# Two transformer-style blocks with mixers, cross-attention, feed-forward, convolution and differential attention

A Trainium2 kernel in Tile, and a series of changes to it. Each change is traced through the code, then its result is given.

The products with the large weight matrices run through one list, `units`: each unit loads a weight tile by DMA, splits it into a high and a low float32r part, and multiplies it with operands split the same way in `LH`. Three matmuls per product (two in the "lr" unit), accumulated in the `accp` PSUM tiles, stand for one fp32 product. Between units `run` calls `step`, which advances the Python generators in `tasks`: they compute norms, mixers, attention and transposes, and write the next operands into `LH`. `run` starts a unit only when its `LH` keys exist, and hands a finished accumulator to the unit's callback, directly or through `late`. Semaphores follow from the order in which reads and writes are traced, and the 30 `gpool` slots, the 8 PSUM tiles and the turn counts of the generators limit how far the work may overlap.

## The inputs

The reference program's inputs, by name, type and shape:

~~~text
x: float32 [1, 256, 2048]
mem: float32 [1, 256, 2048]
norm_g: float32 [1, 3, 2048]
w_in: float32 [1, 2048, 5152]
gla_gk_w: float32 [1, 2, 16, 256]
gla_gk_b: float32 [1, 2, 256]
gla_norm_g: float32 [1, 128]
hy_conv_w: float32 [1, 3, 1536]
hy_ffn_w1: float32 [1, 33, 64]
hy_ffn_b1: float32 [1, 64]
hy_ffn_w2: float32 [1, 64, 64]
hy_ffn_b2: float32 [1, 64]
hy_ffn_w3: float32 [1, 64, 2048]
hy_sin_freq: float32 [1, 64]
hy_decay: float32 [1, 2, 2, 512]
hy_skip: float32 [1, 2, 512]
sc_conv_w: float32 [1, 3, 512]
grp_norm_g: float32 [1, 3, 512]
w_out: float32 [1, 2048, 2048]
mem_norm_g: float32 [2048]
w_xq: float32 [1, 2048, 2048]
w_xkv: float32 [1, 2048, 4096]
w_xo: float32 [1, 2048, 2048]
w_gate_up: float32 [1, 2048, 11264]
w_down: float32 [1, 5632, 2048]
final_norm_g: float32 [2048]
a_norm_g_2: float32 [1, 2048]
a_w_in_2: float32 [1, 2048, 6144]
a_dw_w_2: float32 [1, 31, 2048]
a_dw_b_2: float32 [1, 2048]
a_ln_g_2: float32 [1, 2048]
a_ln_b_2: float32 [1, 2048]
a_w_out_2: float32 [1, 2048, 2048]
kv_norm_g_2: float32 [2048]
w_kv_2: float32 [2048, 4096]
k_norm_g_2: float32 [128]
b_norm_g_2: float32 [1, 2048]
b_w_in_2: float32 [1, 2048, 4096]
b_q_norm_g_2: float32 [1, 128]
b_lambda_2: float32 [1, 4, 128]
b_subln_g_2: float32 [1, 256]
b_w_out_2: float32 [1, 2048, 2048]
~~~

## The kernel

This version passes the check below. Parts that the changes do not touch are left out, as marked.

~~~python
import math
from contextlib import ExitStack
import numpy as np
import concourse.bass as bass
import concourse.tile as tile
from concourse import mybir
from concourse._compat import with_exitstack
F32 = mybir.dt.float32
R32 = mybir.dt.float32r
I32 = mybir.dt.int32
AF = mybir.ActivationFunctionType
ALU = mybir.AluOpType
AX = mybir.AxisListType
P = 128
D = 2048
S = 256
DFF = 5632
EPS = 1e-6
TAPS = 31
NARROW = 2
LAM_INIT = 0.8 - 0.6 * math.exp(-0.3 * (2 - 1))
NEG = -3.0e38
IN_CHUNKS = (("hv", 2080), ("hx1", 2592), ("hx2", 3104), ("qk", 0), ("v", 512), ("g", 1024),
             ("f", 1568), ("sc", 4128), ("sh", 4640), ("sb", 3616))
LR0 = 1536
VEC = (("n0", 16), ("n1", 16), ("n2", 16), ("mem", 16), ("fin", 16), ("an", 16), ("kvn", 16), ("bn", 16),
       ("dwb", 16), ("lng", 16), ("lnb", 16), ("glag", 1), ("grp", 12), ("hyw", 36), ("scw", 12),
       ("kng", 1), ("qng", 1), ("subg", 2), ("hb1", 1), ("hb2", 1), ("hfr", 1), ("dww", TAPS * 16))
VOFF = {}
_o = 0
for _n, _c in VEC:
    VOFF[_n] = _o
    _o += _c
NVEC = _o
@with_exitstack
def two_block_kernel(ctx: ExitStack, tc: tile.TileContext, io: dict):
    nc = tc.nc
    PS = bass.MemoryType.PSUM
    cpool = ctx.enter_context(tc.tile_pool(name="cpool", bufs=1))
    gpool = ctx.enter_context(tc.tile_pool(name="gpool", bufs=30))
    wpool = ctx.enter_context(tc.tile_pool(name="wpool", bufs=6))
    spool = ctx.enter_context(tc.tile_pool(name="spool", bufs=2))
    accp = ctx.enter_context(tc.tile_pool(name="accp", bufs=4, space=PS))
    auxp = ctx.enter_context(tc.tile_pool(name="auxp", bufs=4, space=PS))
    count = [0]
    def g(shape, dt=F32, name="g"):
        count[0] += 1
        return gpool.tile([P] + shape, dt, tag="g", name=f"{name}_{count[0]}")
    def small(shape, name, bufs=6):
        count[0] += 1
        return spool.tile([P] + shape, F32, tag=name, name=f"{name}_{count[0]}", bufs=bufs)
    def const(shape, name, dt=F32):
        return cpool.tile(shape, dt, tag=name, name=name)
    def act(out, in_, func=AF.Copy, **kw):
        nc.scalar.activation(out=out, in_=in_, func=func, **kw)
    def tt(out, a, b, op, eng=None):
        (eng or nc.vector).tensor_tensor(out=out, in0=a, in1=b, op=op)
    def stt(out, a, s, b, op0, op1):
        nc.vector.scalar_tensor_tensor(out=out, in0=a, scalar=s, in1=b, op0=op0, op1=op1)
    def ts(out, a, s1, op0, s2=None, op1=None):
        if op1 is None:
            nc.vector.tensor_scalar(out=out, in0=a, scalar1=s1, scalar2=None, op0=op0)
        else:
            nc.vector.tensor_scalar(out=out, in0=a, scalar1=s1, scalar2=s2, op0=op0, op1=op1)
    def mm(out, lhsT, rhs, start=True, stop=True):
        nc.tensor.matmul(out, lhsT=lhsT, rhs=rhs, start=start, stop=stop)
    def mm3(out, a, b, start=True, stop=True):
        mm(out, a[0], b[0], start, False)
        mm(out, a[0], b[1], False, False)
        mm(out, a[1], b[0], False, stop)
    def at_(pair, *idx):
        return tuple(x[idx] for x in pair)
    def tr(out, in_, n=P):
        nc.tensor.transpose(out, in_, ident[:n, :n])
    def rsqrt(out, t, name, pause=1):
        u = small(list(t.shape[1:]), "ru" + name)
        if pause:
            yield pause
        act(u, t, AF.Sqrt)
        if pause:
            yield pause
        nc.vector.reciprocal(out=out, in_=u)
        stt(u, out, -0.5, out, ALU.mult, ALU.mult)
        tt(u, u, t, ALU.mult)
        stt(out, u, 1.5, out, ALU.add, ALU.mult)
    def rstd(out, ss, n, name, pause=1):
        t = small(list(ss.shape[1:]), "rt" + name)
        ts(t, ss, 1.0 / n, ALU.mult, EPS, ALU.add)
        yield from rsqrt(out, t, name, pause)
    def sumsq(out, x):
        j = small([512], "junk", 1)
        act(j[:, : x.shape[-1]], x, AF.Square, accum_out=out)
# ... lines 93 to 104 left out
    def V(name, i=0, n=P):
        o = VOFF[name] + i
        return vec[:n, o : o + 1]
# ... lines 108 to 110 left out
    def spawn(gen, beside=False):
        tasks.append([gen, 0, beside])
    def take(n):
        while banks[0] < n:
            yield
        banks[0] -= n
        count[0] += 1
        return [auxp.tile([P, 512], F32, tag="aux", name=f"aux{count[0]}_{i}") for i in range(n)]
    def give(n):
        banks[0] += n
    def until(*names):
        while not all(n in done for n in names):
            yield
    def step():
        turns = 2 if "mixers" not in done else 3
        for t in list(tasks):
            if t[1] > 0:
                t[1] -= 1
                continue
            if t[2] and not turns:
                continue
            try:
                w = next(t[0])
                t[1] = (w or 1) - 1
                if w and t[2]:
                    turns -= 1
            except StopIteration:
                tasks.remove(t)
    LH = {}
    def transpose_chunk(ps, x):
        for b in range(2):
            pv = ps[b].rearrange("p (q t) -> p q t", q=2)
            for q in range(2):
                for t in range(2):
                    tr(pv[:, q, t * P : (t + 1) * P], x[:, t, (2 * b + q) * P : (2 * b + q + 1) * P])
    def split_from(name, j, srcs, gains=None):
        hi = g([4, S], R32, "hi")
        lo = g([4, S], R32, "lo")
        if gains is None:
            for b in range(2):
                h = hi[:, 2 * b : 2 * b + 2, :]
                act(h, srcs[b])
                tt(lo[:, 2 * b : 2 * b + 2, :], srcs[b], h.bitcast(F32), ALU.subtract)
        else:
            for k in range(4):
                src = srcs[k // 2][:, k % 2, :]
                act(hi[:, k, :], src, scale=gains[k])
                stt(lo[:, k, :], src, gains[k], hi[:, k, :].bitcast(F32), ALU.mult, ALU.subtract)
        LH[name, j] = (hi, lo)
    def parts_of(src, shape, name, gain=None, n=P):
        pair = g(shape, R32, name + "h"), g(shape, R32, name + "l")
        put_parts(pair, src, gain, n)
        return pair
    def put_parts(pair, src, gain=None, n=P):
        hi, lo = pair[0][:n], pair[1][:n]
        if gain is None:
            act(hi, src)
            tt(lo, src, hi.bitcast(F32), ALU.subtract)
        else:
            act(hi, src, scale=gain)
            stt(lo, src, gain, hi.bitcast(F32), ALU.mult, ALU.subtract)
    def halves(ps):
        return [p.rearrange("p (q t) -> p q t", q=2) for p in ps]
    def to_lhs(x, *targets):
        ps = yield from take(2)
        transpose_chunk(ps, x)
        for name, j, gains in targets:
            split_from(name, j, halves(ps), gains)
        give(2)
    units = []
    def chunk(lhs, w, kunits, done_cb, n=512):
        box = {}
        res = []
        for i, (j, u) in enumerate(kunits):
            res.append(dict(lhs=(lhs, j), w=w, u=u, box=box, first=i == 0, last=i == len(kunits) - 1,
                            cb=done_cb, n=n))
        return res
    def narrow(lhs, w, us, done_cb):
        box = {}
        return [dict(lhs=(lhs, 2 * i), w=w, u=u, box=box, first=i == 0, last=i == 1, cb=done_cb, n=256)
                for i, u in enumerate(us)]
    def pair_order(a, b):
        return a[:-1] + b[:-1] + a[-1:] + b[-1:]
    RAW, AHEAD = 3, 2
    MEMY = (0, 3)
    MIXY = 3
    HALVES = 2
    YPY, FNY, FDY = 1, 1, 1
    WARM, ROWS0 = 9, 2
    CONV_STEP, LAG1, LAG2 = 13, 2, 2
    split_at = [0]
    dma_at = [0]
    raws = {}
    parts = {}
    def emit_dma(i):
        u = units[i]
        if i == 0:
            raws[i] = first
            return
        if u["w"] == "lr":
            return
        t = wpool.tile([P, 4, 512], F32, tag="raw", name=f"raw{i}", bufs=RAW)
        n = 2 if i < HALVES else 4
        for k in range(0, 4, n):
            nc.sync.dma_start(out=t[:, k : k + n, :], in_=io[u["w"]][u["u"]][:, k : k + n, :])
        raws[i] = t
    def emit_split(h):
        i, hf = divmod(h, 2)
        u = units[i]
        if dma_at[0] <= i:
            emit_dma(i)
            dma_at[0] = i + 1
        if u["w"] == "lr":
            if hf == 0:
                lrw = g([16, 32], name="lrw")
                nc.gpsimd.dma_start(out=lrw, in_=io["lrw"])
                ab = g([16, 2, 32], R32, name="lrs")
                act(ab[:, :, 0, :], lrw)
                tt(ab[:, :, 1, :], lrw, ab[:, :, 0, :].bitcast(F32), ALU.subtract)
                parts[i, 0] = ab
            return
        src = raws[i][:, 2 * hf : 2 * hf + 2, :]
        a = wpool.tile([P, 2, 512], R32, tag="wh", name=f"wh{h}")
        b = wpool.tile([P, 2, 512], R32, tag="wl", name=f"wl{h}")
        parts[i, hf] = (a, b)
        if h == 0:
            for k in range(2):
                first_x(k)
                act(a[:, k, :], src[:, k, :])
                tt(b[:, k, :], src[:, k, :], a[:, k, :].bitcast(F32), ALU.subtract)
            return
        act(a, src)
        tt(b, src, a.bitcast(F32), ALU.subtract, u.get("eng"))
        if hf == 1:
            del raws[i]
    def ahead(h):
        h = min(h, 2 * len(units))
        while split_at[0] < h:
            emit_split(split_at[0])
            split_at[0] += 1
            i = split_at[0] // 2
            while dma_at[0] < min(i + RAW, len(units)):
                emit_dma(dma_at[0])
                dma_at[0] += 1
    def emit_mm(i, hf):
        u = units[i]
        box = u["box"]
        if u["first"] and hf == 0:
            box["ps"] = [accp.tile([P, 512], F32, tag="acc", name=f"acc{i}_{t}") for t in range(2)]
        ps = box["ps"]
        if u["w"] == "lr":
            if hf:
                return
            w = parts.pop((i, 0)).rearrange("p k a n -> p k (a n)")
            for k in range(16):
                for e, x in enumerate(LH["x", k // 4]):
                    mm(ps[0][:64, :S], w[:, k, :], x[:, k % 4, :], k + e == 0, k + e == 16)
            return
        wh, wl = parts.pop((i, hf))
        if u["n"] == 256:
            wh, wl = (w.rearrange("p k (a n) -> p (k a) n", a=2) for w in (wh, wl))
            ks = [(u["lhs"][1] + hf, q, q) for q in range(4)]
        else:
            ks = [(u["lhs"][1], 2 * hf + q, q) for q in range(2)]
        n = u["n"]
        for e, (j, k, q) in enumerate(ks):
            hi, lo = LH[u["lhs"][0], j]
            f = u["first"] and hf == 0 and e == 0
            l = u["last"] and hf == 1 and e == len(ks) - 1
            for t in range(2):
                o = ps[t][:, :n]
                a, b = hi[:, k, t * P : (t + 1) * P], lo[:, k, t * P : (t + 1) * P]
                mm(o, a, wh[:, q, :], f, False)
                mm(o, a, wl[:, q, :], False, False)
                mm(o, b, wh[:, q, :], False, l)
    def late(u):
        yield from until("r " + u["lhs"][0])
        u["cb"](u["box"]["ps"])
    def run():
        for i, u in enumerate(units):
            l, j = u["lhs"]
            keys = [(l, j)] if u["n"] == 512 else [(l, j), (l, j + 1)] if u["n"] == 256 else [(l, k) for k in range(4)]
            n = 0
            while not all(k in LH for k in keys):
                step()
                n += 1
                assert n < 200, (keys, u["w"], i, [t[0].__name__ for t in tasks])
            for hf in range(2):
                emit_mm(i, hf)
                ahead(int(2 * i + hf + 1 + 2 * AHEAD))
            if u["last"]:
                if l not in ("x", "mem") or "r " + l in done:
                    u["cb"](u["box"]["ps"])
                else:
                    spawn(late(u))
            step()
        n = 0
        while tasks:
            step()
            n += 1
            assert n < 500, [t[0].__name__ for t in tasks]
    def scaled(ps, rr, func=AF.Copy, name="ev", n=512):
        o = g([2, n], name=name)
        for t in range(2):
            act(o[:, t, :], ps[t][:, :n], func, scale=rr[:, t : t + 1])
        return o
    X = {}
    MIX = {}
    def load_chunk(src, c, name):
        o = g([2, 512], name=name)
        nc.gpsimd.dma_start(out=o, in_=io[src].rearrange("(t p) d -> p t d", p=P)[:, :, c * 512 : (c + 1) * 512])
        return o
    class Rows:
        def __init__(self, key, eng):
            self.key, self.eng, self.acc = key, eng, None
        def add(self, raw):
            act(raw, raw, AF.Square)
            if self.acc is None:
                self.acc = raw
            else:
                tt(self.acc, self.acc, raw, ALU.add, self.eng)
        def finish(self):
            acc, key = self.acc, self.key
            for n in (2, 1):
                tt(acc[:, 0:n, :], acc[:, 0:n, :], acc[:, n : 2 * n, :], ALU.add, self.eng)
            yield 1 if key == "x" else MEMY[1]
            (ps,) = yield from take(1)
            for t in range(2):
                mm(ps[:, t : t + 1], acc[:, 0, t * P : (t + 1) * P], ones)
            ss = small([2], "ss" + key, 1)
            nc.vector.tensor_copy(ss, ps[:, 0:2])
            give(1)
            yield from rstd(r[key], ss, D, key, 0 if key == "x" else 1)
            if key == "x":
                ts(r["qk"], r["x"], 0.125, ALU.mult)
            done.add("r " + key)
    def finish_stats(ss, out, n, key):
        s2 = small([2, 2], "s2" + key, 1)
        tt(s2, ss[:, 0:2, :], ss[:, 2:4, :], ALU.add)
        s1 = small([2], "s1" + key, 1)
        tt(s1, s2[:, 0, :], s2[:, 1, :], ALU.add)
        yield from rstd(out, s1, n, key)
    def load_rows(src, j, q=None):
        raw = g([4, S], name="raw" + src)
        (q or nc.gpsimd).dma_start(out=raw, in_=io[src][:, 4 * j : 4 * j + 4, :])
        return raw
    def operand(raw, name, gains, j):
        rv = raw.rearrange("p (a q) t -> p a q t", a=2)
        split_from(name, j, [rv[:, 0], rv[:, 1]], gains)
    def mem_operands():
        yield from until("in sc")
        rows = Rows("mem", nc.gpsimd)
        raws = [load_rows("memT", j) for j in range(2)]
        yield from until("in sh")
        for j in range(4):
            raw = raws.pop(0)
            operand(raw, "mem", [V("mem", 4 * j + k) for k in range(4)], j)
            yield 1
            rows.add(raw)
            if j < 2:
                raws.append(load_rows("memT", j + 2))
            if MEMY[0]:
                yield MEMY[0]
        yield from rows.finish()
    def mix_done(y, grp, gains):
        ss = small([2], "ssg%d" % grp, 1)
        for t in range(2):
            sumsq(ss[:, t : t + 1], y[:, t, :])
        yield 1
        rr = small([2], "rg%d" % grp, 1)
        yield from rstd(rr, ss, 512, "g%d" % grp)
        for t in range(2):
            act(y[:, t, :], y[:, t, :], scale=rr[:, t : t + 1])
        yield MIXY
        yield from to_lhs(y, ("mix", grp, gains))
    def short_conv(x, wname, wbase):
        ps = yield from take(2)
        transpose_chunk(ps, x)
        hv = halves(ps)
        y = g([4, S], name="scy")
        for k in range(4):
            w = [V(wname, (wbase + k) * 3 + j) for j in range(3)]
            src = hv[k // 2][:, k % 2, :]
            act(y[:, k, :], src, scale=w[1])
            stt(y[:, k, 1:S], src[:, 0 : S - 1], w[0], y[:, k, 1:S], ALU.mult, ALU.add)
            stt(y[:, k, 0 : S - 1], src[:, 1:S], w[2], y[:, k, 0 : S - 1], ALU.mult, ALU.add)
        give(2)
        yield 2
        ps = yield from take(2)
        for t in range(2):
            for k in range(4):
                tr(ps[t][:, k * P : (k + 1) * P], y[:, k, t * P : (t + 1) * P])
        return ps
    def hyena_short(i):
        n = ("hv", "hx1", "hx2")[i]
        yield 1
        ps = yield from short_conv(MIX.pop(n), "hyw", 4 * i)
        o = g([2, 512], name=n + "c")
        for t in range(2):
            act(o[:, t, :], ps[t])
        give(2)
        MIX[n + "c"] = o
        done.add(n + "c")
    def reduce_sin(out, x, n):
        k = g([S], name="sk")
        magic = 12582912.0
        ts(k[:n], x, 1.0 / (2 * math.pi), ALU.mult, magic, ALU.add)
        ts(k[:n], k[:n], magic, ALU.subtract)
        c1 = 6.28125
        c2 = float(np.float32(2 * math.pi - c1).view(np.uint32) & np.uint32(0xFFFFF000))
        c2 = float(np.array([int(c2)], np.uint32).view(np.float32)[0])
        c3 = 2 * math.pi - c1 - c2
        for c in (c1, c2, c3):
            stt(x, k[:n], -c, x, ALU.mult, ALU.add)
        lim = 3.1415925
        ts(x, x, lim, ALU.min, -lim, ALU.max)
        act(out, x, AF.Sin)
    def hyena_filter():
        def loaded(shape, name, src, n=P):
            raw = g(shape, name=name)
            nc.sync.dma_start(out=raw[:n], in_=src)
            yield 2
            return parts_of(raw[:n], shape, name, n=n)
        featT = g([S], name="featT")
        nc.sync.dma_start(out=featT[:33], in_=io["featT"])
        w3 = []
        for o in range(2):
            w3.append((yield from loaded([2, 512], "hyw3", io["hyw3"][:, o], 64)))
        hprev = None
        for layer in range(2):
            (ps,) = yield from take(1)
            if layer == 0:
                mm(ps[:64, :S], hyw1, featT[:33])
            else:
                mm(ps[:64, :S], hyw2, hprev[:64])
            x = g([S], name="sx")
            ts(x[:64], ps[:64, :S], V("hb1" if layer == 0 else "hb2", 0, 64), ALU.add, V("hfr", 0, 64), ALU.mult)
            give(1)
            h = g([S], name="sh")
# ... lines 450 to 453 left out
        fqs = g([2, 512], name="fq")
        fz = yield from loaded([2, 512], "fz", io["fz"])
        MIX["fz"] = fz
        for o in range(2):
            dec = g([2, 512], name="dec")
            nc.sync.dma_start(out=dec, in_=io["decay"][o : o + 1, :].partition_broadcast(P))
            sk = small([512], "skip", 1)
            nc.sync.dma_start(out=sk[0:1], in_=io["skip"][o : o + 1, :])
            yield 2
            act(dec, dec, AF.Abs)
            hh = [g([2, 512], name="hh%d" % d) for d in range(2)]
            for d in range(2):
                ps = yield from take(2)
                for t in range(2):
                    mm3(ps[t], at_(hp, slice(0, 64), slice(t * P, (t + 1) * P)), at_(w3[o], slice(0, 64), d))
                for t in range(2):
                    act(hh[d][:, t, :], dec[:, d, :], AF.Exp, scale=negt[:, t : t + 1])
                    tt(hh[d][:, t, :], ps[t], hh[d][:, t, :], ALU.mult)
                give(2)
                yield 1
            nc.vector.memset(hh[1][0:1, 0, :], 0.0)
            a = g([2, 512], name="fa")
            tt(a, hh[0], hh[1], ALU.add)
            tt(a[0:1, 0, :], a[0:1, 0, :], sk[0:1], ALU.add)
            tt(hh[1], hh[0], hh[1], ALU.subtract)
            ap = parts_of(a, [2, 512], "fa")
            yield 1
            dp = parts_of(hh[1], [2, 512], "fd")
            yield FDY
            fre = g([2, 512], name="fre")
            fp = g([2, 512], name="fp")
            fq = fqs[:, o, :]
            def freq(ps, c0, x):
                for k in range(2):
                    mm3(ps, at_(fz, slice(None), k, slice(c0, c0 + P)), at_(x, slice(None), k), k == 0, k == 1)
            for b in range(2):
                ps = yield from take(2)
                freq(ps[0], b * P, ap)
# ... lines 492 to 503 left out
            MIX["filt", o] = (fre, fp, fq)
            done.add("filt%d" % o)
            yield 1
            if o == 0:
                MIX["iz"] = yield from loaded([4, S], "iz", io["iz"])
                done.add("iz")
    def long_conv(z, o):
        fre, fp, fq = MIX.pop(("filt", o))
        fz = MIX["fz"]
        zp = parts_of(z, [2, 512], "z")
        yield from until("iz")
        iz = MIX["iz"]
        out = yield from take(2)
        yield 1
        for b in range(2):
            ps = yield from take(2)
            for q in range(2):
                for k in range(2):
                    mm3(ps[q], at_(fz, slice(None), k, slice(q * 256 + b * P, q * 256 + (b + 1) * P)),
                        at_(zp, slice(None), k), k == 0, k == 1)
            yr = g([2, 512], name="yraw")
            tmp = g([2, 512], name="ytmp")
            tt(yr[:, 0, :], ps[0], fre[:, b, :], ALU.mult)
            tt(yr[:, 1, :], ps[0], fp[:, b, :], ALU.mult)
            tt(tmp[:, 0, :], ps[1], fp[:, b, :], ALU.mult)
            tt(tmp[:, 1, :], ps[1], fq if b == 0 else fre[:, b, :], ALU.mult)
            give(2)
            tt(yr[:, 0, :], yr[:, 0, :], tmp[:, 0, :], ALU.subtract)
            tt(yr[:, 1, :], yr[:, 1, :], tmp[:, 1, :], ALU.add)
            yield 1
            yp = parts_of(yr, [2, 512], "yp")
            yield YPY
            for t in range(2):
                for q in range(2):
                    mm3(out[t], at_(iz, slice(None), 2 * q + b, slice(t * P, (t + 1) * P)), at_(yp, slice(None), q),
                        b + q == 0, b + q == 2)
        return out
    def hyena():
        yield from until("hvc", "hx1c", "filt0")
        ps = yield from long_conv(MIX.pop("hvc"), 0)
        x1 = MIX.pop("hx1c")
        for t in range(2):
            tt(x1[:, t, :], ps[t], x1[:, t, :], ALU.mult)
        give(2)
        yield from until("hx2c", "filt1")
        ps = yield from long_conv(x1, 1)
        x2 = MIX.pop("hx2c")
# ... lines 551 to 554 left out
        MIX.pop("iz")
        done.add("hyena")
        yield from mix_done(x2, 2, [V("grp", 4 + k) for k in range(4)])
    def gla():
        yield from until("gla in", "hyena")
        gl = g([8, P], name="gl")
        nc.sync.dma_start(out=gl, in_=io["gl"])
        gkw = g([2, 512], name="gkw")
        nc.sync.dma_start(out=gkw[:64, 0, :], in_=io["gkw"])
        nc.sync.dma_start(out=gkw[:, 1, :], in_=io["gkb"].partition_broadcast(P))
        yield 2
        glm, gmask = gl[:, 0:6], gl[:, 6:8]
        glr = g([6, P], R32, "glr")
        act(glr, glm)
        indr = small([2], "indr", 1).bitcast(R32)
        act(indr, ind)
        qk, v, sg, lr = (MIX.pop(k) for k in ("qk", "v", "g", "lr"))
# ... lines 572 to 576 left out
        for t in range(2):
            stt(gk[:, t, :], ps[t], r["x"][:, t : t + 1], gkw[:, 1, :], ALU.mult, ALU.add)
        give(2)
        yield 1
        stt(ab, gk, -1.0, gk, ALU.mult, ALU.min)
        yield 1
        act(ab, ab, AF.Exp)
        act(ab, ab, AF.Ln, bias=ones)
        yield 1
        stt(gk, gk, 0.0, ab, ALU.min, ALU.subtract)
        yield 1
        gp = parts_of(gk, [2, 512], "gkp")
# ... lines 589 to 603 left out
        k4 = qk[:, :, 256:512].rearrange("p t (h k) -> p t h k", h=4)
        def times(kind, src, t):
            ev = e[kind][:, t, :].rearrange("p (h d k) -> p h d k", h=4, d=2)
            tt(ev, ev, src[:, t].unsqueeze(2).to_broadcast([P, 4, 2, 64]), ALU.mult)
# ... lines 608 to 629 left out
        def S_(n):
            return st[n // 2][:, n % 2, :]
# ... lines 632 to 682 left out
        for t in range(2):
            (ps,) = yield from take(1)
            for h in range(4):
                hs = slice(h * P, (h + 1) * P)
                mm(ps[:, hs], sc[:, t, hs], v[:, t, hs], True, False)
                for c in range(2):
# ... lines 689 to 702 left out
    def fnet():
        fn = g([2, 512], name="fn")
        nc.sync.dma_start(out=fn, in_=io["fn"])
        cc = g([2, P], name="cc")
        nc.sync.dma_start(out=cc, in_=io["cc"])
        up = parts_of(MIX.pop("f"), [2, 512], "fu")
        yield 2
        fp = parts_of(fn, [2, 512], "fnp")
        ccp = parts_of(cc, [2, P], "ccp")
        yield FNY
        ab = [(g([2, 512], R32, "fnh"), g([2, 512], R32, "fnl")) for _ in range(2)]
        for gr in range(4):
            (ps,) = yield from take(1)
            for k in range(2):
                mm3(ps, at_(up, slice(None), k, slice(gr * P, (gr + 1) * P)), at_(fp, slice(None), k), k == 0, k == 1)
            put_parts(at_(ab[gr // 2], slice(None), gr % 2), ps)
            give(1)
            yield 1
        y = g([2, 512], name="yb")
        for t in range(2):
            (ps,) = yield from take(1)
            for gr in range(4):
                for q in range(2):
                    mm3(ps[:, gr * P : (gr + 1) * P],
                        at_(ab[gr // 2], slice(None), gr % 2, slice(q * 256 + t * P, q * 256 + (t + 1) * P)),
                        at_(ccp, slice(None), q), q == 0, q == 1)
            act(y[:, t, :], ps)
            give(1)
        yield 1
        yield from mix_done(y, 1, [V("grp", k) for k in range(4)])
    def shortconv():
# ... lines 734 to 739 left out
        give(2)
        yield from until("in sb")
        tt(y, y, MIX.pop("sb"), ALU.mult)
        yield 1
        yield from mix_done(y, 3, [V("grp", 8 + k) for k in range(4)])
    def in_done(name):
        def cb(ps):
            rx = r["x"]
            if name == "g":
                MIX[name] = scaled(ps, rx, AF.Silu, name)
                done.add("gla in")
            elif name == "qk":
                o = g([2, 512], name="qk")
                for t in range(2):
                    act(o[:, t, 0:256], ps[t][:, 0:256], scale=r["qk"][:, t : t + 1])
                    act(o[:, t, 256:512], ps[t][:, 256:512], scale=rx[:, t : t + 1])
                MIX[name] = o
            elif name == "lr":
# ... lines 758 to 778 left out
    KT, VM = {}, {}
    def key_done(h):
        def task(k):
            yield 1
            ps = yield from take(2)
            transpose_chunk(ps, k)
            o = g([4, S], name="KT")
            for b in range(2):
                act(o[:, 2 * b : 2 * b + 2, :], halves(ps)[b])
            give(2)
            KT[h] = o
        def cb(ps):
            spawn(task(scaled(ps, r["mem"], name="k")))
        return cb
    def val_done(h):
        def cb(ps):
            VM[h] = scaled(ps, r["mem"], name="VM")
        return cb
    for c in range(8):
        units += chunk("mem", "w_xkv", [(j, 4 * c + j) for j in range(4)], key_done(c) if c < 4 else val_done(c - 4))
    SSX = {}
    def residual(key, nxt, j):
        def task():
            yield 1
# ... lines 803 to 810 left out
        def cb(ps):
            if j == 0:
                SSX[key] = small([4, 2], "ss" + key, 1)
            for t in range(2):
                tt(X[j][:, t, :], X[j][:, t, :], ps[t], ALU.add)
            spawn(task())
        return cb
    def load_x():
        for c in range(4):
            X[c] = load_chunk("x", c, "X")
            yield 1
    def out_first(ps):
        pass
    MIXORD = (2, 1, 3, 0)
# ... lines 825 to 871 left out
    def q_done(h):
        def cb(ps):
            spawn(head(h, scaled(ps, r["qk"], name="q")))
        return cb
# ... lines 876 to 880 left out
    GU = {}
    def gate_done(j):
        def cb(ps):
            GU[j] = scaled(ps, r["f"], AF.Silu, "gate")
        return cb
    def up_done(j):
        def task():
            yield 1
            yield from to_lhs(GU.pop(j), ("act", j, None))
        def cb(ps):
            for t in range(2):
                stt(GU[j][:, t, :], ps[t], r["f"][:, t : t + 1], GU[j][:, t, :], ALU.mult, ALU.mult)
            spawn(task())
        return cb
    def gate_up(j):
        return (chunk("ff", "w_gate_up", [(k, 4 * j + k) for k in range(4)], gate_done(j))
                + chunk("ff", "w_gate_up", [(k, 4 * (11 + j) + k) for k in range(4)], up_done(j)))
    def add_only(c):
        def cb(ps):
            for t in range(2):
                tt(X[c][:, t, :], X[c][:, t, :], ps[t], ALU.add)
        return cb
# ... lines 903 to 928 left out
        def cb(ps):
            if c == 0:
                SSX["h3"] = small([4, 2], "ssh3", 1)
                SSX["h34"] = small([4, 2], "ssh34", 1)
            for t in range(2):
                tt(X[c][:, t, :], X[c][:, t, :], ps[t], ALU.add)
            spawn(task())
# ... lines 936 to 944 left out
    CV, ZT = {}, {}
    bst = small([2, 8, 6], "bst", 1)
    def a_done(c, n=512):
        def cb(ps):
            CV["a", c] = scaled(ps, r["h34"], name="a", n=n)
        return cb
    YQ = []
    conv_busy = [0]
    def conv_load(y, c0):
        (ps,) = yield from take(1)
        pv = ps.rearrange("p (q t) -> p q t", q=2)
        for q in range(2):
            for t in range(2):
                tr(pv[:, q, t * P : (t + 1) * P], y[:, t, c0 + q * P : c0 + (q + 1) * P])
        return pv
# ... lines 960 to 970 left out
    def conv():
        left = CONV_STEP
        for n in range(8):
            while not YQ:
                yield 1
                left = CONV_STEP
            c, half, pv = YQ[0]
            if half == 0:
                acc = g([4, S], name="cacc")
            for q in range(2):
                kb = 4 * c + 2 * half + q
                act(acc[:, 2 * half + q, :], pv[:, q, :], AF.Identity, scale=V("dww", kb * TAPS + TAPS - 1), bias=V("dwb", kb))
            for s in range(1, TAPS):
                for q in range(2):
                    if not left:
                        yield 1
                        left = CONV_STEP
                    kb = 4 * c + 2 * half + q
                    o = acc[:, 2 * half + q, s:S]
                    stt(o, pv[:, q, 0 : S - s], V("dww", kb * TAPS + TAPS - 1 - s), o, ALU.mult, ALU.add)
                    left -= 1
            YQ.pop(0)
            give(1)
            spawn(conv_back(c, half, acc))
# ... lines 995 to 1009 left out
    def b_done(c, n=512):
        def cb(ps):
            s = scaled(ps, r["h34"], AF.Sigmoid, "sig", n)
            a = CV.pop(("a", c))
            tt(a, a, s, ALU.mult)
            for i in range(n // 256):
                CV["y", c + i] = (a, 256 * i)
        return cb
    def z_done(c):
        def task(z):
            yield 1
            ps = yield from take(2)
            transpose_chunk(ps, z)
            o = g([4, S], name="zT")
            for b in range(2):
                act(o[:, 2 * b : 2 * b + 2, :], halves(ps)[b])
            give(2)
            ZT[c] = o
        def cb(ps):
            spawn(task(scaled(ps, r["h34"], AF.Silu, "z")))
        return cb
    def layer_norm():
        yield from until(*["conv%d" % c for c in range(8)])
        mv = small([2, 2], "mv", 1)
        for t in range(2):
            nc.vector.bn_aggr(out=mv[:, t, :], in_=bst[:, t])
        rr = small([2, 1], "rln", 1)
        yield from rstd(rr, mv[:, :, 1:2], 1, "ln", 0)
        xs = [CV.pop(("c", c)) for c in range(4)]
        for x in xs:
            for t in range(2):
                ts(x[:, t, :], x[:, t, :], mv[:, t, 0:1], ALU.subtract, rr[:, t, :], ALU.mult)
        prev = None
        for c in range(5):
            if c < 4:
                ps = yield from take(2)
                transpose_chunk(ps, xs[c])
                o = g([4, S], name="ln")
                for k in range(4):
                    act(o[:, k, :], halves(ps)[k // 2][:, k % 2, :], AF.Silu, scale=V("lng", 4 * c + k), bias=V("lnb", 4 * c + k))
                give(2)
                while c not in ZT:
                    yield 1
                tt(o, o, ZT.pop(c), ALU.mult)
            if prev is not None:
                ov = prev.rearrange("p (a q) t -> p a q t", a=2)
                split_from("ao", c - 1, [ov[:, 0], ov[:, 1]])
            prev = o
# ... lines 1058 to 1068 left out
    def kvb(j):
        return [("kv", j, [V("kvn", 4 * j + k) for k in range(4)]), ("b", j, [V("bn", 4 * j + k) for k in range(4)])]
    for c in range(4):
        units += chunk("ao", "a_w_out", [(j, 4 * c + j) for j in range(4)], residual("b", kvb, c))
    KB, VB, QB, OB = {}, {}, {}, {}
    def lam():
        bl = g([2, 2, P], name="bl")
        nc.gpsimd.dma_start(out=bl, in_=io["lam"].partition_broadcast(P))
        yield 1
        tt(bl[:, :, 0, :], bl[:, :, 0, :], bl[:, :, 1, :], ALU.mult)
        s = small([2], "lams", 1)
        nc.vector.tensor_reduce(out=s, in_=bl[:, :, 0, :], axis=AX.X, op=ALU.add)
        act(s, s, AF.Exp)
        tt(neglam, s[:, 1:2], s[:, 0:1], ALU.subtract)
        ts(neglam, neglam, LAM_INIT, ALU.subtract)
    def qk_done(c, into, gain, scale):
        def task(x):
            sq = g([2, 512], name="sq")
# ... lines 1087 to 1110 left out
        def cb(ps):
            spawn(task(scaled(ps, r["b"], name="qk")), True)
        return cb
    def vb_done(c):
        def cb(ps):
            VB[c] = scaled(ps, r["b"], name="VB")
        return cb
# ... lines 1118 to 1127 left out
    def diff_head(c, hh, q, k, v, o, left):
# ... lines 1129 to 1160 left out
        (ps,) = yield from take(1)
        vs = slice(hh * 256, hh * 256 + 256)
        for b, (o0, kb) in enumerate(((0, 0), (256, 0), (256, 1))):
            mm3(ps[:, o0 : o0 + 256], at_(d, slice(None), slice(b * P, (b + 1) * P)), at_(v, slice(None), kb, vs),
                b < 2, b != 1)
        act(o[:, :, vs], ps.rearrange("p (t d) -> p t d", t=2))
# ... lines 1167 to 1175 left out
        left[0] -= 1
        if not left[0]:
            OB[c] = o
    def zb_done(c):
        def task(z):
            while c not in OB:
                yield 1
            o = OB.pop(c)
            tt(o, o, z, ALU.mult)
            yield 1
            yield from to_lhs(o, ("bo", c, [V("subg", k % 2) for k in range(4)]))
        def cb(ps):
            spawn(task(scaled(ps, r["b"], AF.Silu, "zb")))
        return cb
    for c in range(4):
        units += chunk("kv", "w_kv", [(j, 4 * c + j) for j in range(4)], qk_done(c, KB, V("kng"), 1.0))
    for c in range(4):
        units += chunk("kv", "w_kv", [(j, 4 * (4 + c) + j) for j in range(4)], vb_done(c))
    for c in range(4):
        units += chunk("b", "b_w_in", [(j, 4 * c + j) for j in range(4)], qk_done(c, QB, V("qng"), P ** -0.5))
    for c in range(4):
        units += chunk("b", "b_w_in", [(j, 4 * (4 + c) + j) for j in range(4)], zb_done(c))
    def last_done(c):
        def cb(ps):
            ov = io["out"].rearrange("(t p) d -> p t d", p=P)
            for t in range(2):
                tt(X[c][:, t, :], X[c][:, t, :], ps[t], ALU.add)
                nc.sync.dma_start(out=ov[:, t, c * 512 : (c + 1) * 512], in_=X[c][:, t, :])
        return cb
    bo = [chunk("bo", "b_w_out", [(j, 4 * c + j) for j in range(4)], last_done(c)) for c in range(4)]
    units += pair_order(bo[0], bo[1]) + bo[2] + bo[3]
    def at(n, gen, beside=False):
        def later():
            yield n
            yield from gen
        spawn(later(), beside)
    with tc.manual_schedule():
        nc.vector.memset(ones, 1.0)
        act(neglam, ones)
        warm = small([512], "junk", 1)
        nc.vector.memset(warm, 0.0)
        wb = warm.bitcast(mybir.dt.bfloat16)[:, :512]
        wps = auxp.tile([P, 512], F32, tag="aux", name="warm")
        for _ in range(WARM):
            mm(wps, wb[:, :P], wb)
        n0 = VOFF["n0"]
        nc.gpsimd.dma_start(out=vec[:, n0 : n0 + 16], in_=io["vec"][:, n0 : n0 + 16])
        first = wpool.tile([P, 4, 512], F32, tag="raw", name="raw0", bufs=RAW)
        x0 = g([4, S], name="rawxT")
        LH["x", 0] = g([4, S], R32, "hi"), g([4, S], R32, "lo")
        def first_x(k):
            hi, lo = LH["x", 0]
            act(hi[:, k, :], x0[:, k, :], scale=V("n0", k))
            stt(lo[:, k, :], x0[:, k, :], V("n0", k), hi[:, k, :].bitcast(F32), ALU.mult, ALU.subtract)
        w0 = io["w_in"][0]
        for a, b in ((0, 1), (1, 2), (2, 4)):
            if a != 1:
                xs = slice(a, 2 * b if a == 0 else b)
                nc.sync.dma_start(out=x0[:, xs, :], in_=io["xT"][:, xs, :])
            nc.sync.dma_start(out=first[:, a:b, :], in_=w0[:, a:b, :])
        xr = [x0]
        for j in range(4):
            if j:
                xr.append(load_rows("xT", j, nc.sync))
            if j < RAW:
                emit_dma(j)
        dma_at[0] = RAW
        for j in range(4):
            if j:
                operand(xr[j], "x", [V("n0", 4 * j + k) for k in range(4)], j)
            ahead(min(2 * j + 1, int(1 + 2 * AHEAD)))
            if j == 0:
                first_x(2)
                first_x(3)
            ahead(min(2 * j + 2, int(1 + 2 * AHEAD)))
        def starts():
            nc.sync.dma_start(out=vec[:, n0 + 16 :], in_=io["vec"][:, n0 + 16 :])
            for t, n in ((ident, "ident"), (negt, "negt"), (ind, "ind"), (hyw1, "hyw1"), (hyw2, "hyw2")):
                nc.sync.dma_start(out=t, in_=io[n])
            rows = Rows("x", nc.vector)
            yield ROWS0
            for j in range(4):
                rows.add(xr[j])
                if j == 1:
                    yield 1
            yield from rows.finish()
            tt(ga, vec[:, VOFF["fin"] : VOFF["fin"] + 16], vec[:, VOFF["an"] : VOFF["an"] + 16], ALU.mult)
        spawn(starts())
        at(2, hyena_filter(), True)
        spawn(hyena(), True)
        spawn(gla(), True)
        spawn(mem_operands())
        at(64, load_x())
        at(100, lam())
        spawn(conv_feed())
        spawn(conv())
        spawn(layer_norm())
        run()
def _units(w, cols=None):
    k, n = w.shape
    return np.ascontiguousarray(
        w.reshape(k // 512, 4, P, n // 512, 512).transpose(3, 0, 2, 1, 4)).reshape(-1, P, 4, 512)
def _col(v):
    return v.reshape(-1, P).T
def _constants():
    f = np.float64
    c = {"ident": np.eye(P)}
    pos = np.arange(S, dtype=np.float32)
# ... lines 1284 to 1315 left out
def _arrays(inp):
    a = {k: np.asarray(v) for k, v in inp.items()}
    o = {}
    x, mem = a["x"][0], a["mem"][0]
    o["x"], o["mem"] = x, mem
    for n, v in (("xT", x), ("memT", mem)):
        o[n] = np.ascontiguousarray(v.T.reshape(16, P, S).transpose(1, 0, 2))
    w = a["w_in"][0]
    o["w_in"] = _units(np.concatenate([w[:, c : c + 512] for _, c in IN_CHUNKS], 1))
    o["lrw"] = np.ascontiguousarray(w[:, LR0 : LR0 + 32].reshape(16, P, 32).transpose(1, 0, 2))
    for n, v in (("w_xkv", a["w_xkv"][0]), ("w_out", a["w_out"][0]), ("w_xq", a["w_xq"][0]), ("w_xo", a["w_xo"][0]),
# ... lines 1327 to 1334 left out
    def put(name, v):
        vec[: v.shape[0], VOFF[name] : VOFF[name] + v.shape[1]] = v
# ... lines 1337 to 1365 left out
def kernel(**inputs):
# ... lines 1367 to 1370 left out
    io = {n: nc.dram_tensor(f"in_{n}_dram", v.shape, mybir.dt.from_np(v.dtype), kind="ExternalInput").ap()
          for n, v in arrays.items()}
    io["out"] = nc.dram_tensor("out_0_dram", (S, D), F32, kind="ExternalOutput").ap()
# ... lines 1374 to 1378 left out
~~~

## The check

Each version is built for the chip and then run in the instruction-level simulator with its race detector on. The run must end, and the outputs must be finite and agree with the reference within bounds. A version can fail by a data race (a PSUM bank conflict among them), a semaphore race, a deadlock, NaN or inf, wrong values, a read of memory that it has not written, or a refusal by the build. The simulator fills memory that was never written with NaN and refuses most reads of bytes that still belong to an earlier tile. Tile gives a tile its slot at its first write; tiles of one tag take their slots in the order in which the code first writes them, while other ready work may be reordered; a deadlock over slots is found when the kernel is built.

## Change 1, to the kernel above

~~~diff
--- before.py
+++ after.py
@@ -299,7 +299,7 @@
                 emit_mm(i, hf)
                 ahead(int(2 * i + hf + 1 + 2 * AHEAD))
             if u["last"]:
-                if l not in ("x", "mem") or "r " + l in done:
+                if "r x" in done:
                     u["cb"](u["box"]["ps"])
                 else:
                     spawn(late(u))
@@ -308,6 +308,8 @@
         while tasks:
             step()
             n += 1
+            if stop is not None and n > 60:
+                break
             assert n < 500, [t[0].__name__ for t in tasks]
     def scaled(ps, rr, func=AF.Copy, name="ev", n=512):
         o = g([2, n], name=name)
~~~

The change makes `run` call a finished unit's callback directly whenever "r x" is in `done`, whatever operand the unit uses, and adds an early exit on `stop` to the final task loop. Two things are to be checked: whether `r["mem"]` is written before the callbacks from `key_done` and `val_done` read it, and whether `stop` is bound to a value where `run` evaluates it.

`r["mem"]` is written by `nc.vector.reciprocal(out=out, in_=u)`, reached from `rows.finish()` in `mem_operands`. Call the turn that passes `until("in sh")` turn 0. `operand` runs in turns 0 to 3, the row sums close in turn 4, `MEMY[1]` is 3, and `rsqrt` pauses twice, so the reciprocal is traced in turn 9.

`run` waits only for `LH` keys and gives one `step()` per unit. In `IN_CHUNKS` only "sb" follows "sh": its four units and the first three "mem" units give turns 1 to 7, and the one "lr" unit, whose place is not printed, could add at most one more. After the fourth, "r x" is long in `done`, so `key_done(0)` calls `scaled(ps, r["mem"], name="k")` at once. That `act` takes `scale=rr[:, t : t + 1]` from bytes no earlier instruction has written, and no dependency can hold it back.

`stop` has no binding in the printed signature, which is a second fault. It is looked up only inside `while tasks:` after the last unit. `last_done` spawns nothing, and the tasks feeding operands have ended by then, so the body is not entered. The break is at `r["mem"]`.

Verdict: it reads memory that it has not written, or goes out of bounds.

Result: the version read memory that it had not written, or went out of bounds.

~~~text
RuntimeError: Attempt to read data for sbuf tensor r_mem_83 (id: 16) accessed memory that's uninitialized
~~~

## Change 2, to the kernel above

This one passes the check and is taken as given; a later change starts from it.

~~~diff
--- before.py
+++ after.py
@@ -33,7 +33,7 @@
     _o += _c
 NVEC = _o
 @with_exitstack
-def two_block_kernel(ctx: ExitStack, tc: tile.TileContext, io: dict):
+def two_block_kernel(ctx: ExitStack, tc: tile.TileContext, io: dict, dbg=None, stop=None):
     nc = tc.nc
     PS = bass.MemoryType.PSUM
     cpool = ctx.enter_context(tc.tile_pool(name="cpool", bufs=1))
@@ -195,7 +195,7 @@
     MEMY = (0, 3)
     MIXY = 3
     HALVES = 2
-    YPY, FNY, FDY = 1, 1, 1
+    YPY, FNY, FDY = 2, 1, 1
     WARM, ROWS0 = 9, 2
     CONV_STEP, LAG1, LAG2 = 13, 2, 2
     split_at = [0]
@@ -308,6 +308,8 @@
         while tasks:
             step()
             n += 1
+            if stop is not None and n > 60:
+                break
             assert n < 500, [t[0].__name__ for t in tasks]
     def scaled(ps, rr, func=AF.Copy, name="ev", n=512):
         o = g([2, n], name=name)
@@ -1209,6 +1211,8 @@
             yield n
             yield from gen
         spawn(later(), beside)
+    if stop is not None:
+        del units[stop:]
     with tc.manual_schedule():
         nc.vector.memset(ones, 1.0)
         act(neglam, ones)
@@ -1271,6 +1275,8 @@
         spawn(conv())
         spawn(layer_norm())
         run()
+        if dbg is not None:
+            dbg(locals())
 def _units(w, cols=None):
     k, n = w.shape
     return np.ascontiguousarray(
~~~

## Change 3, to the kernel above

~~~diff
--- before.py
+++ after.py
@@ -210,9 +210,7 @@
         if u["w"] == "lr":
             return
         t = wpool.tile([P, 4, 512], F32, tag="raw", name=f"raw{i}", bufs=RAW)
-        n = 2 if i < HALVES else 4
-        for k in range(0, 4, n):
-            nc.sync.dma_start(out=t[:, k : k + n, :], in_=io[u["w"]][u["u"]][:, k : k + n, :])
+        nc.sync.dma_start(out=t, in_=io[u["w"]][u["u"]])
         raws[i] = t
     def emit_split(h):
         i, hf = divmod(h, 2)
@@ -232,15 +230,9 @@
         src = raws[i][:, 2 * hf : 2 * hf + 2, :]
         a = wpool.tile([P, 2, 512], R32, tag="wh", name=f"wh{h}")
         b = wpool.tile([P, 2, 512], R32, tag="wl", name=f"wl{h}")
-        parts[i, hf] = (a, b)
-        if h == 0:
-            for k in range(2):
-                first_x(k)
-                act(a[:, k, :], src[:, k, :])
-                tt(b[:, k, :], src[:, k, :], a[:, k, :].bitcast(F32), ALU.subtract)
-            return
         act(a, src)
         tt(b, src, a.bitcast(F32), ALU.subtract, u.get("eng"))
+        parts[i, hf] = (a, b)
         if hf == 1:
             del raws[i]
     def ahead(h):
~~~

The change loads each weight tile in `emit_dma` with one transfer and removes the `h == 0` branch of `emit_split`, so the first half is split like the others. Two things are to be checked: whether the split of half 0 reads only parts of `first` that its separate transfers have filled, and whether all four slices of `LH["x", 0]` are written before `emit_mm` reads them.

`first` is filled by three transfers: slice 0, slice 1, and slices 2 to 3. For half 0 `src` covers slices 0 and 1, so `act(a, src)` now reads both together. Both transfers are traced before `ahead` traces that read, and it depends on each of them. The first place holds, and the one-piece load in `emit_dma` moves the same bytes.

`LH["x", 0]` is bound to two fresh tiles. The start loop skips `operand` at `j == 0` through `if j:`, so only `first_x` fills this pair. Its calls were `first_x(k)` for `k` in `range(2)`, inside the removed branch, and `first_x(2)` and `first_x(3)`. After the diff, slices 0 and 1 of `hi` and `lo` have no writer.

The key exists in `LH`, so `run` does not wait. `emit_mm(0, 0)` builds `ks` with `k` equal to 0 and 1, and its first matmul takes slice 0 of `hi` as stationary operand. The kernel wrote nothing there, so the product is meaningless on a chip too.

Verdict: it reads memory that it has not written, or goes out of bounds.

Result: the version read memory that it had not written, or went out of bounds.

~~~text
RuntimeError: Attempt to read data for sbuf tensor hi_4_109 (id: 26) accessed memory that's uninitialized
~~~

## Change 4, on top of change 2

This one passes the check and is taken as given; later changes start from it.

~~~diff
--- before.py
+++ after.py
@@ -192,11 +192,8 @@
     def pair_order(a, b):
         return a[:-1] + b[:-1] + a[-1:] + b[-1:]
     RAW, AHEAD = 3, 2
-    MEMY = (0, 3)
-    MIXY = 3
-    HALVES = 2
-    YPY, FNY, FDY = 2, 1, 1
-    WARM, ROWS0 = 9, 2
+    MEMY = (1, 1)
+    WARM, ROWS0 = 14, 2
     CONV_STEP, LAG1, LAG2 = 13, 2, 2
     split_at = [0]
     dma_at = [0]
@@ -205,14 +202,15 @@
     def emit_dma(i):
         u = units[i]
         if i == 0:
-            raws[i] = first
+            t = wpool.tile([P, 4, 512], F32, tag="raw", name="raw0", bufs=RAW)
+            for h in range(2):
+                nc.sync.dma_start(out=t[:, 2 * h : 2 * h + 2, :], in_=io[u["w"]][u["u"]][:, 2 * h : 2 * h + 2, :])
+            raws[i] = t
             return
         if u["w"] == "lr":
             return
         t = wpool.tile([P, 4, 512], F32, tag="raw", name=f"raw{i}", bufs=RAW)
-        n = 2 if i < HALVES else 4
-        for k in range(0, 4, n):
-            nc.sync.dma_start(out=t[:, k : k + n, :], in_=io[u["w"]][u["u"]][:, k : k + n, :])
+        nc.sync.dma_start(out=t, in_=io[u["w"]][u["u"]])
         raws[i] = t
     def emit_split(h):
         i, hf = divmod(h, 2)
@@ -232,15 +230,9 @@
         src = raws[i][:, 2 * hf : 2 * hf + 2, :]
         a = wpool.tile([P, 2, 512], R32, tag="wh", name=f"wh{h}")
         b = wpool.tile([P, 2, 512], R32, tag="wl", name=f"wl{h}")
-        parts[i, hf] = (a, b)
-        if h == 0:
-            for k in range(2):
-                first_x(k)
-                act(a[:, k, :], src[:, k, :])
-                tt(b[:, k, :], src[:, k, :], a[:, k, :].bitcast(F32), ALU.subtract)
-            return
         act(a, src)
         tt(b, src, a.bitcast(F32), ALU.subtract, u.get("eng"))
+        parts[i, hf] = (a, b)
         if hf == 1:
             del raws[i]
     def ahead(h):
@@ -367,12 +359,10 @@
         for j in range(4):
             raw = raws.pop(0)
             operand(raw, "mem", [V("mem", 4 * j + k) for k in range(4)], j)
-            yield 1
             rows.add(raw)
             if j < 2:
                 raws.append(load_rows("memT", j + 2))
-            if MEMY[0]:
-                yield MEMY[0]
+            yield MEMY[0]
         yield from rows.finish()
     def mix_done(y, grp, gains):
         ss = small([2], "ssg%d" % grp, 1)
@@ -383,7 +373,7 @@
         yield from rstd(rr, ss, 512, "g%d" % grp)
         for t in range(2):
             act(y[:, t, :], y[:, t, :], scale=rr[:, t : t + 1])
-        yield MIXY
+        yield 1
         yield from to_lhs(y, ("mix", grp, gains))
     def short_conv(x, wname, wbase):
         ps = yield from take(2)
@@ -481,7 +471,7 @@
             ap = parts_of(a, [2, 512], "fa")
             yield 1
             dp = parts_of(hh[1], [2, 512], "fd")
-            yield FDY
+            yield 1
             fre = g([2, 512], name="fre")
             fp = g([2, 512], name="fp")
             fq = fqs[:, o, :]
@@ -534,7 +524,7 @@
             tt(yr[:, 1, :], yr[:, 1, :], tmp[:, 1, :], ALU.add)
             yield 1
             yp = parts_of(yr, [2, 512], "yp")
-            yield YPY
+            yield 1
             for t in range(2):
                 for q in range(2):
                     mm3(out[t], at_(iz, slice(None), 2 * q + b, slice(t * P, (t + 1) * P)), at_(yp, slice(None), q),
@@ -711,7 +701,7 @@
         yield 2
         fp = parts_of(fn, [2, 512], "fnp")
         ccp = parts_of(cc, [2, P], "ccp")
-        yield FNY
+        yield 1
         ab = [(g([2, 512], R32, "fnh"), g([2, 512], R32, "fnl")) for _ in range(2)]
         for gr in range(4):
             (ps,) = yield from take(1)
@@ -1223,34 +1213,15 @@
         for _ in range(WARM):
             mm(wps, wb[:, :P], wb)
         n0 = VOFF["n0"]
-        nc.gpsimd.dma_start(out=vec[:, n0 : n0 + 16], in_=io["vec"][:, n0 : n0 + 16])
-        first = wpool.tile([P, 4, 512], F32, tag="raw", name="raw0", bufs=RAW)
-        x0 = g([4, S], name="rawxT")
-        LH["x", 0] = g([4, S], R32, "hi"), g([4, S], R32, "lo")
-        def first_x(k):
-            hi, lo = LH["x", 0]
-            act(hi[:, k, :], x0[:, k, :], scale=V("n0", k))
-            stt(lo[:, k, :], x0[:, k, :], V("n0", k), hi[:, k, :].bitcast(F32), ALU.mult, ALU.subtract)
-        w0 = io["w_in"][0]
-        for a, b in ((0, 1), (1, 2), (2, 4)):
-            if a != 1:
-                xs = slice(a, 2 * b if a == 0 else b)
-                nc.sync.dma_start(out=x0[:, xs, :], in_=io["xT"][:, xs, :])
-            nc.sync.dma_start(out=first[:, a:b, :], in_=w0[:, a:b, :])
-        xr = [x0]
+        nc.sync.dma_start(out=vec[:, n0 : n0 + 16], in_=io["vec"][:, n0 : n0 + 16])
+        xr = []
         for j in range(4):
-            if j:
-                xr.append(load_rows("xT", j, nc.sync))
+            xr.append(load_rows("xT", j, nc.sync))
             if j < RAW:
                 emit_dma(j)
         dma_at[0] = RAW
         for j in range(4):
-            if j:
-                operand(xr[j], "x", [V("n0", 4 * j + k) for k in range(4)], j)
-            ahead(min(2 * j + 1, int(1 + 2 * AHEAD)))
-            if j == 0:
-                first_x(2)
-                first_x(3)
+            operand(xr[j], "x", [V("n0", 4 * j + k) for k in range(4)], j)
             ahead(min(2 * j + 2, int(1 + 2 * AHEAD)))
         def starts():
             nc.sync.dma_start(out=vec[:, n0 + 16 :], in_=io["vec"][:, n0 + 16 :])
~~~

## Change 5, on top of change 4

~~~diff
--- before.py
+++ after.py
@@ -192,7 +192,6 @@
     def pair_order(a, b):
         return a[:-1] + b[:-1] + a[-1:] + b[-1:]
     RAW, AHEAD = 3, 2
-    MEMY = (1, 1)
     WARM, ROWS0 = 14, 2
     CONV_STEP, LAG1, LAG2 = 13, 2, 2
     split_at = [0]
@@ -276,7 +275,7 @@
                 mm(o, a, wl[:, q, :], False, False)
                 mm(o, b, wh[:, q, :], False, l)
     def late(u):
-        yield from until("r " + u["lhs"][0])
+        yield from until("r x")
         u["cb"](u["box"]["ps"])
     def run():
         for i, u in enumerate(units):
@@ -291,7 +290,7 @@
                 emit_mm(i, hf)
                 ahead(int(2 * i + hf + 1 + 2 * AHEAD))
             if u["last"]:
-                if l not in ("x", "mem") or "r " + l in done:
+                if "r x" in done:
                     u["cb"](u["box"]["ps"])
                 else:
                     spawn(late(u))
@@ -327,7 +326,7 @@
             acc, key = self.acc, self.key
             for n in (2, 1):
                 tt(acc[:, 0:n, :], acc[:, 0:n, :], acc[:, n : 2 * n, :], ALU.add, self.eng)
-            yield 1 if key == "x" else MEMY[1]
+            yield 1
             (ps,) = yield from take(1)
             for t in range(2):
                 mm(ps[:, t : t + 1], acc[:, 0, t * P : (t + 1) * P], ones)
@@ -337,7 +336,7 @@
             yield from rstd(r[key], ss, D, key, 0 if key == "x" else 1)
             if key == "x":
                 ts(r["qk"], r["x"], 0.125, ALU.mult)
-            done.add("r " + key)
+                done.add("r x")
     def finish_stats(ss, out, n, key):
         s2 = small([2, 2], "s2" + key, 1)
         tt(s2, ss[:, 0:2, :], ss[:, 2:4, :], ALU.add)
@@ -362,7 +361,7 @@
             rows.add(raw)
             if j < 2:
                 raws.append(load_rows("memT", j + 2))
-            yield MEMY[0]
+            yield 1
         yield from rows.finish()
     def mix_done(y, grp, gains):
         ss = small([2], "ssg%d" % grp, 1)
@@ -1213,15 +1212,34 @@
         for _ in range(WARM):
             mm(wps, wb[:, :P], wb)
         n0 = VOFF["n0"]
-        nc.sync.dma_start(out=vec[:, n0 : n0 + 16], in_=io["vec"][:, n0 : n0 + 16])
-        xr = []
+        nc.gpsimd.dma_start(out=vec[:, n0 : n0 + 16], in_=io["vec"][:, n0 : n0 + 16])
+        first = wpool.tile([P, 4, 512], F32, tag="raw", name="raw0", bufs=RAW)
+        x0 = g([4, S], name="rawxT")
+        LH["x", 0] = g([4, S], R32, "hi"), g([4, S], R32, "lo")
+        def first_x(k):
+            hi, lo = LH["x", 0]
+            act(hi[:, k, :], x0[:, k, :], scale=V("n0", k))
+            stt(lo[:, k, :], x0[:, k, :], V("n0", k), hi[:, k, :].bitcast(F32), ALU.mult, ALU.subtract)
+        w0 = io["w_in"][0]
+        for a, b in ((0, 1), (1, 2), (2, 4)):
+            if a != 1:
+                xs = slice(a, 2 * b if a == 0 else b)
+                nc.sync.dma_start(out=x0[:, xs, :], in_=io["xT"][:, xs, :])
+            nc.sync.dma_start(out=first[:, a:b, :], in_=w0[:, a:b, :])
+        xr = [x0]
         for j in range(4):
-            xr.append(load_rows("xT", j, nc.sync))
+            if j:
+                xr.append(load_rows("xT", j, nc.sync))
             if j < RAW:
                 emit_dma(j)
         dma_at[0] = RAW
         for j in range(4):
-            operand(xr[j], "x", [V("n0", 4 * j + k) for k in range(4)], j)
+            if j:
+                operand(xr[j], "x", [V("n0", 4 * j + k) for k in range(4)], j)
+            ahead(min(2 * j + 1, int(1 + 2 * AHEAD)))
+            if j == 0:
+                first_x(2)
+                first_x(3)
             ahead(min(2 * j + 2, int(1 + 2 * AHEAD)))
         def starts():
             nc.sync.dma_start(out=vec[:, n0 + 16 :], in_=io["vec"][:, n0 + 16 :])
@@ -1246,8 +1264,6 @@
         spawn(conv())
         spawn(layer_norm())
         run()
-        if dbg is not None:
-            dbg(locals())
 def _units(w, cols=None):
     k, n = w.shape
     return np.ascontiguousarray(
~~~

The change restores the start-up with `first`, `x0` and `first_x`, makes "r x" the only gate for callbacks, and drops `MEMY` and the `dbg` call. Two things are to be checked: whether slices 0 and 1 of `LH["x", 0]` are written before `emit_mm` reads them, and whether `r["mem"]` is written before the callbacks of the "mem" units read it.

`LH["x", 0]` is bound to two fresh tiles, and `if j:` again keeps `operand` from running at `j == 0`, so only `first_x` can fill them. The diff brings back its definition and the calls `first_x(2)` and `first_x(3)`. The calls for 0 and 1 belonged to an `h == 0` branch of `emit_split`, which the version it starts from does not have and the diff does not add: half 0 goes straight to `act(a, src)`. `emit_dma(0)` also still loads its own tile, so `first` is never read.

The key is in `LH`, so `run` emits unit 0 without a wait. `ks` holds `k` equal to 0 and 1, and the first matmul reads slice 0 of `hi`, which no instruction has written.

`r["mem"]` is written four turns after `LH["mem", 3]`, every pause being 1. With `done.add("r x")` as the only mark that `finish` sets, turn counts alone order it against the "mem" callbacks; that gate is missing. Those callbacks come after the fourth "mem" unit, far behind unit 0, so the break at `hi` is met first.

Verdict: it reads memory that it has not written, or goes out of bounds.

Result: the version read memory that it had not written, or went out of bounds.

~~~text
RuntimeError: Attempt to read data for sbuf tensor hi_4_114 (id: 26) accessed memory that's uninitialized
~~~
